# A change to a kernel

A Trainium2 kernel in raw Bass. Each change is traced through the code before it is run; then its result is given, and at the end why.

## The inputs

From the reference program:

~~~python
D_MODEL = 1024
BATCH = 1
SEQ = 512
DEPTH = 1
CHUNK = 64
Q_BLOCK = 128
SB_HEADS = 8
SB_HD = 64
SB_DIM = SB_HEADS * SB_HD
ML_HEADS = 4
ML_HD = 128
ML_DIM = ML_HEADS * ML_HD
CONV_W = 4
MEM_LEN = 256
MEM_HEADS = 4
MEM_HD = 128
MEM_DIM = MEM_HEADS * MEM_HD
N_BRANCH = 3
N_KEYS = 128
N_EXPERTS = N_KEYS * N_KEYS
PEER_HEADS = 8
PEER_QDIM = 256
PEER_HALF = PEER_QDIM // 2
PEER_TOPK = 16
PEER_BLOCK = 128
EPS = 1e-6
IN_COLS = 3 * SB_DIM + 3 * ML_DIM + 2 * ML_HEADS + ML_DIM + MEM_DIM + N_BRANCH * D_MODEL
kernel_name = "hybrid_stickbreak_mlstm_memxattn_peer"
_drawn_inputs = setup_inputs
def setup_inputs(seed: int = 0) -> dict:
    key = jax.random.key(seed)
    ks = jax.random.split(key, 26)
    def nrm(k, shape, scale):
        return jax.random.normal(k, shape, jnp.float32) * scale
    L = DEPTH
    return {
        "x": nrm(ks[0], (BATCH, SEQ, D_MODEL), 1.0),
        "mem": nrm(ks[1], (BATCH, MEM_LEN, D_MODEL), 1.0),
        "g_mix": 1.0 + nrm(ks[2], (L, D_MODEL), 0.1),
        "w_in": nrm(ks[3], (L, D_MODEL, IN_COLS), D_MODEL ** -0.5),
        "b_igate": nrm(ks[4], (L, ML_HEADS), 0.1),
        "b_fgate": 3.0 + nrm(ks[5], (L, ML_HEADS), 0.5),
        "conv_w": nrm(ks[6], (L, CONV_W, 2 * ML_DIM), 0.5),
        "conv_b": nrm(ks[7], (L, 2 * ML_DIM), 0.02),
        "ml_norm_g": 1.0 + nrm(ks[8], (L, ML_HD), 0.1),
        "mem_norm_g": 1.0 + nrm(ks[9], (L, D_MODEL), 0.1),
        "w_mem_kv": nrm(ks[10], (L, D_MODEL, 2 * MEM_DIM), D_MODEL ** -0.5),
        "q_norm_g": 1.0 + nrm(ks[11], (L, MEM_HD), 0.1),
        "k_norm_g": 1.0 + nrm(ks[12], (L, MEM_HD), 0.1),
        "w_sb_o": nrm(ks[13], (L, SB_DIM, D_MODEL), SB_DIM ** -0.5),
        "w_ml_o": nrm(ks[14], (L, ML_DIM, D_MODEL), ML_DIM ** -0.5),
        "w_mem_o": nrm(ks[15], (L, MEM_DIM, D_MODEL), MEM_DIM ** -0.5),
        "b_gate": nrm(ks[16], (L, N_BRANCH * D_MODEL), 0.1),
        "w_out": nrm(ks[17], (L, D_MODEL, D_MODEL), D_MODEL ** -0.5),
        "g_ffn": 1.0 + nrm(ks[18], (L, D_MODEL), 0.1),
        "w_peer_q": nrm(ks[19], (L, D_MODEL, PEER_HEADS * PEER_QDIM), D_MODEL ** -0.5),
        "peer_k1": nrm(ks[20], (L, PEER_HEADS, N_KEYS, PEER_HALF), PEER_HALF ** -0.5),
        "peer_k2": nrm(ks[21], (L, PEER_HEADS, N_KEYS, PEER_HALF), PEER_HALF ** -0.5),
        "peer_u": nrm(ks[22], (L, N_EXPERTS, D_MODEL), D_MODEL ** -0.5),
        "peer_v": nrm(ks[23], (L, N_EXPERTS, D_MODEL), 0.5),
    }
def setup_inputs(seed=0):
    import zlib
    import numpy as np
    out = dict(_drawn_inputs(seed))
    spreads = {}
    factors = {'b_igate': 64.0, 'conv_b': 3.348, 'q_norm_g': 3.16, 'k_norm_g': 3.259}
    for name, (base, spread) in spreads.items():
        noise = np.random.default_rng([zlib.crc32(name.encode()), seed]).standard_normal(out[name].shape)
        drawn = base * np.exp(spread * noise) if base else spread * noise
        out[name] = __import__('jax').numpy.asarray(drawn.astype(out[name].dtype))
    for name, factor in factors.items():
        out[name] = (out[name] * factor).astype(out[name].dtype)
    return out
~~~

## The kernel

This version passes the check below. Parts that the changes do not touch are left out, as marked.

~~~python
from contextlib import ExitStack
import concourse.bass as bass
import numpy as np
from concourse import mybir
F32 = mybir.dt.float32
F32R = mybir.dt.float32r
BF16 = mybir.dt.bfloat16
U32 = mybir.dt.uint32
ALU = mybir.AluOpType
ACT = mybir.ActivationFunctionType
AX = mybir.AxisListType
P = 128
T = 512
TT = T // P
D = 1024
KD = D // P
MEM = 256
MT = MEM // P
SBH, SBD = 8, 64
MLH = 4
NH = 4
HD = 128
BANK = 512
CAUSAL_AT = [0, 512, 1024, 896]
CAUSAL = 1280
EPS = 1e-6
HD_SCALE = HD ** -0.5
PH = 8
TOPK = 16
NKEYS = 128
NEG = -3.0e38
GT = 8
PAIR = 2
BLK = 32
NBLK = T // BLK
CH = 4
NCH = NKEYS // CH
# ... lines 38 to 43 stand in the diff
ITEMS = 102
PARTS = ((0, 0), (0, 1), (1, 0))
EXP_AFTER, TURN_AFTER = (10, 20, 30, 40), (20, 30, 40, 46)
C_MIX, C_MEM, C_FFN, C_BGATE, C_CONVW, C_CONVB, C_MLG, C_QG, C_KG, NCOLS = 0, 8, 16, 24, 48, 80, 88, 89, 90, 91
def at_least(eng, sem, value):
    if isinstance(value, int) and value <= 0:
        return
    eng.wait_ge(sem, value)
def build(nc, A, out, gates_dram, pre_dram, acts_dram):
    ctx = ExitStack()
    with ctx:
        def sb(name, cols, dt=F32, rows=P):
            return ctx.enter_context(nc.sbuf_tensor(name, [rows, cols], dt))
        def sem(name):
            return ctx.enter_context(nc.semaphore(name))
        ident = sb("ident", P)
        neg_tri = sb("neg_tri", P)
        neg_ones = sb("neg_ones", P)
        iota_top = sb("iota_top", TOPK)
        eps_col = sb("eps_col", 1)
        cols = sb("cols", NCOLS)
        qg_scaled = sb("qg_scaled", 1)
        bif = sb("bif", 2, rows=4)
        sums = sb("sums", 64)
        roots = sb("roots", 64)
        rstd = sb("rstd", 64)
        key_cols = sb("key_cols", 32)
        den = sb("den", 32)
        STORE = 52240
        place = {}
        def carve(name, at, size, dt=F32):
            assert at + size <= STORE, (name, at + size)
            with ExitStack() as held:
                if at:
                    held.enter_context(nc.sbuf_tensor("before_" + name, [P, at], F32))
                place[name] = held.enter_context(nc.sbuf_tensor(name, [P, size], dt))
            return place[name][:, :]
        def carve_r(name, at, size):
            return carve(name, at, size, F32R)
        xs = carve("xs", 0, 4096)
        mems = carve("mems", 4096, 2048)
        xT_r = carve_r("xT_r", 6144, 8192)
        w_raw = carve("w_raw", 14336, 4096)
        w_r = carve_r("w_r", 18432, 4096)
        projT = carve("projT", 22528, 8192)
        sb_v = carve("sb_v", 30720, 2048)
        ml_v = carve("ml_v", 32768, TT * MLH * (HD + 1))
        ml_o = carve("ml_o", 34832, 2048)
        mem_q = carve("mem_q", 36880, 2048)
        y_sbT = carve("y_sbT", 38928, 2048)
        y_mlT = carve("y_mlT", 40976, 2048)
        y_memT = carve("y_memT", 43024, 2048)
        rows = carve("rows", 40976, 4096)
        work = carve("work", 45072, 5120)
# ... lines 98 to 117 left out
        u_raw = [carve(f"uraw{s}", at, 1024) for s, at in enumerate((12288, 13312, 22528, 23552))]
        u_pairs = [carve_r(f"u_r{s}", at, 2048) for s, at in enumerate((24576, 10240, 18432, 20480))]
# ... lines 120 to 135 left out
        v_pairs = [carve_r(f"v_r{s}", at, 2048) for s, at in enumerate((28672, 30720, 32768, 24576))]
# ... lines 137 to 175 left out
        r_abs, r_f, r_lf, r_b, r_a, r_max, r_m, r_zero = (row(n) for n in range(8))
# ... lines 177 to 209 left out
        ps = ctx.enter_context(nc.psum_tensor("ps", [P, 8 * BANK], F32))
        def bank(b, n=1):
            return ps[:, b * BANK:(b + n) * BANK]
# ... lines 213 to 223 left out
        proj_out, n_out, pq_out, h_out = sem("proj_out"), sem("n_out"), sem("pq_out"), sem("h_out")
# ... lines 225 to 229 left out
        rows_made, thr_made, cols_turned, cols_out = sem("rows_made"), sem("thr_made"), sem("cols_turned"), sem("cols_out")
# ... lines 231 to 233 left out
        suffix_done, a_ready, a_masked, y_done, y_out = (
            sem("suffix_done"), sem("a_ready"), sem("a_masked"), sem("y_done"), sem("y_out"))
# ... lines 236 to 269 left out
        def _(pool):
# ... lines 271 to 310 left out
            low_ws(0, I_G + 2)
            mask_keep(0)
            low_ws(I_G + 2, 1)
            for h in range(SBH):
# ... lines 315 to 317 left out
                low_ws(I_G + 2 * h + 3, 2)
            for h in range(MLH):
                pool.wait_ge(w_ready, h + 1)
                keep_causal(lk[h % 2], False, w_masked)
                if h >= 1:
                    low_ws(I_G + 18 + h, 1)
            low_ws(I_G + 22, 4)
# ... lines 325 to 334 left out
        def _(sp):
# ... lines 336 to 345 left out
            with sp.Fori(1, (I_G + 2) // 4) as i:
                for s in range(4):
                    load_item(i * 4 + s, s)
            load_item(I_G + 2, 0)
            load_item(I_G + 3, 1)
            for m in range(24):
                load_item(I_G + m + 4, (I_G + m) % 4)
# ... lines 353 to 355 left out
            sp.wait_ge(my_done, NH)
# ... lines 357 to 448 left out
        def _(pe):
            def turn(dst, src, rows_=P):
                return pe.transpose(dst, src, ident[0:rows_, 0:rows_])
# ... lines 452 to 455 left out
                for k in range(KD):
                    if landed is not None:
                        pe.wait_ge(landed, k + 1)
                    for ww, wa in PARTS:
                        ins = pe.matmul(bank(b), wr4[:, s, ww, k * P:(k + 1) * P], act[:, wa, k, :],
                                        start=k == 0 and ww + wa == 0, stop=k == KD - 1 and ww == 1)
                ins.then_inc(item_done, 1)
            def n_item(n, s, j, b0, act, tiles, landed=None):
                take_item(n)
                for k in range(2):
                    if landed is not None:
                        pe.wait_ge(landed, (2 * j + k) // 2 + 1)
                    for t in range(tiles):
                        for ww, wa in PARTS:
                            ins = pe.matmul(bank(b0 + t), act[:, wa, 2 * j + k, t * P:(t + 1) * P],
                                            wr4[:, s, ww, k * BANK:(k + 1) * BANK],
                                            start=j == 0 and k == 0 and ww + wa == 0,
                                            stop=j == 3 and k == 1 and ww == 1, skip_group_check=True)
                ins.then_inc(item_done, 1)
            pe.wait_ge(const_set, CONSTS)
            pe.wait_ge(const_made, 3)
            pe.wait_ge(scaled, TT)
            for k in range(KD):
                for i in range(TT):
                    ins = turn(bank(k)[:, i * P:(i + 1) * P], xs3[:, i, k * P:(k + 1) * P])
                ins.then_inc(turned, 1)
            for n in range(4):
                t_item(n, n % 2, n, xr4, landed=xT_out if n == 0 else None)
            pe.wait_ge(scaled, TT + MT)
            for k in range(KD):
                for i in range(MT):
                    ins = turn(bank(4 + k // 2)[:, (k % 2 * MT + i) * P:(k % 2 * MT + i + 1) * P],
                               mems3[:, i, k * P:(k + 1) * P])
                ins.then_inc(turned, 1)
            with pe.Fori(1, I_IF // 4) as i:
                for s in range(4):
                    pe.wait_ge(proj_out, i * 4 + (s - 3))
                    t_item(i * 4 + s, s % 2, s, xr4)
            for g in range(2):
                pe.wait_ge(proj_out, I_IF - 3 + g)
                t_item(I_IF + g, g, g, xr4)
            for b in range(4):
                if b == 0:
                    pe.wait_ge(memT_out, KD)
                elif b == 1:
                    pe.wait_ge(proj_out, I_IF)
                    pe.wait_ge(rows_made, 1)
                elif b >= 2:
                    pe.wait_ge(n_out, (b - 1) * TT)
                for j in range(4):
                    n = I_N + 4 * b + j
                    n_item(n, n % 2, j, 4 * (1 - b % 2), xr4, TT)
            pe.wait_ge(n_out, 3 * TT)
            for b in range(2):
# ... lines 510 to 523 stand in the diff
                return ps[:, at:at + T - q0 * P]
            def part(buf, kt, q0=None, q1=TT):
                q0 = kt if q0 is None else q0
                return buf[:, CAUSAL_AT[kt] + (q0 - kt) * P:CAUSAL_AT[kt] + (q1 - kt) * P]
            def sb_scores(h):
                at_least(pe, a_ready, h - 1)
                r = slice(SBD * (h % 2), SBD * (h % 2) + SBD)
                for kt in range(TT):
                    ins = pe.matmul(causal(h % 2, kt), projT3[r, 4 + h // 2, kt * P:(kt + 1) * P],
                                    projT3[r, h // 2, kt * P:T], start=kt != 3, stop=False, skip_group_check=True)
                ins.then_inc(z_ready, 1)
            def sb_suffix(h):
                pe.wait_ge(keep_masked, h + 1)
                for kt in range(TT):
                    for k2 in range(kt, TT):
                        ins = pe.matmul(causal(h % 2, kt, k2), neg_tri[:, :] if k2 == kt else neg_ones[:, :],
                                        part(lk[h % 2], k2), start=False, stop=k2 == TT - 1, skip_group_check=True)
                ins.then_inc(suffix_done, 1)
            def sb_values(h):
                pe.wait_ge(a_masked, h + 1)
                at_least(pe, y_out, h - 1)
                r = slice(SBD * (h % 2), SBD * (h % 2) + SBD)
                for kt in range(TT):
                    ins = pe.matmul(bank(6)[r, kt * P:T], sb_v3[:, kt, h * SBD:(h + 1) * SBD],
                                    part(aw[h % 2], kt), start=kt == 0, stop=kt == TT - 1)
                ins.then_inc(y_done, 1)
            def gate_item(m):
                at_least(pe, pre_out, m)
                n = I_G + m
                t_item(n, n % 2, 7, xr4)
            sb_scores(0)
# ... lines 555 to 563 stand in the diff
            sb_values(SBH - 1)
            pe.wait_ge(silu_done, 8)
            pe.wait_ge(sel_made, 2)
            pe.wait_ge(y_out, SBH)
            def ml_scores(h):
                at_least(pe, num_out, h - 1)
                at_least(pe, d_ready, h)
                pe.matmul(bank(6), sel3[:, h, :], r_max, start=True, stop=True)
                for kt in range(TT):
                    ins = pe.matmul(causal(h % 2, kt), projT3[:, 12 + h, kt * P:(kt + 1) * P],
                                    projT3[:, 8 + h, kt * P:T], start=kt != 3, stop=True, skip_group_check=True)
                ins.then_inc(s_ready, 1)
            def ml_values(h):
                pe.wait_ge(w_masked, h + 1)
                for t in range(TT):
                    at = (h % 2 * 3 + t // 2) * BANK + (t % 2) * (HD + 1)
                    for kt in range(t + 1):
                        ins = pe.matmul(ps[:, at:at + HD + 1], part(lk[h % 2], kt, t, t + 1), ml_v4[:, kt, h, :],
                                        start=kt == 0, stop=kt == t)
                ins.then_inc(num_done, 1)
            ml_scores(0)
            ml_scores(1)
            gate_item(17)
            for h in range(MLH):
                ml_values(h)
                if h + 2 < MLH:
                    ml_scores(h + 2)
                gate_item(18 + h)
            pe.wait_ge(qk_normed, 1)
            pe.wait_ge(num_out, MLH)
            for h in range(NH):
                for t in range(TT):
                    ins = turn(bank(h)[:, t * P:(t + 1) * P], mem_q3[:, t, h * HD:(h + 1) * HD])
                ins.then_inc(qkT_done, 1)
            for h in range(NH):
                for t in range(MT):
                    ins = turn(bank(4 + h // 2)[:, (h % 2 * MT + t) * P:(h % 2 * MT + t + 1) * P],
                               mem_k3[:, t, h * HD:(h + 1) * HD])
            ins.then_inc(qkT_done, 1)
            gate_item(22)
            pe.wait_ge(qkT_out, NH + 1)
            def mem_scores(h):
                at_least(pe, mexp_ready, h - 1)
                for t in range(TT):
                    at = (h % 2) * 2 * BANK + t * MEM
                    ins = pe.matmul(ps[:, at:at + MEM], mem_qT3[:, h, t * P:(t + 1) * P], mem_kT3[:, h, :],
# ... lines 610 to 620 stand in the diff
                    for t in range(TT):
# ... lines 622 to 627 stand in the diff
                    ins = pe.matmul(bank(6), mem_v3[:, m, h * HD:(h + 1) * HD], probsT[:, h % 2, m, :],
                                    start=m == 0, stop=m == MT - 1)
                ins.then_inc(my_done, 1)
            pe.wait_ge(ml_normed, 1)
            pe.wait_ge(mexp_ready, NH)
            for h in range(MLH):
                for t in range(TT):
                    ins = turn(bank(h)[:, t * P:(t + 1) * P], y_ml4[:, t, h, :])
                ins.then_inc(mlT_done, 1)
            def branch(b):
                pe.wait_ge(y_lo, b + 1)
                for i in range(4):
                    n, b0 = I_BR + i, (4 + 2 * i) % 8
                    take_item(b * 4 + n)
                    if isinstance(b, int) and b == 0:
                        pe.wait_ge(*((mpT_out, NH), (my_out, NH), (mlT_out, 2), (mlT_out, MLH))[i])
                    else:
                        pe.wait_ge(br_used, b * 8 + (2 * i - 6))
                    for e in range(2):
                        for k in range(4):
                            for ww, wa in PARTS:
                                at = (wa * 4 + k) * T
                                act = y_r[:, at:at + T] if isinstance(b, int) else y_r[:, bass.ds(b * 8 * T + at, T)]
                                ins = pe.matmul(bank(b0 + e), wr4[:, n % 2, ww, (e * 4 + k) * P:(e * 4 + k + 1) * P],
                                                act, start=k == 0 and ww + wa == 0, stop=k == 3 and ww == 1)
                    ins.then_inc(item_done, 1)
            branch(0)
            with pe.Fori(1, 3) as b:
                branch(b)
            pe.wait_ge(gated, 24)
            for b in range(2):
                for j in range(4):
                    n = I_OUT + 4 * b + j
                    n_item(n, n % 2, j, 4 * b, gr4, TT, landed=m_lo if b == 0 else None)
            pe.wait_ge(h_normed, 1)
            for k in range(KD):
                for i in range(TT):
                    ins = turn(bank(k)[:, i * P:(i + 1) * P], hs3[:, i, k * P:(k + 1) * P])
                ins.then_inc(hT_done, 1)
            def key_scores(g, s):
                pe.wait_ge(pq_out, g + 1)
                at_least(pe, score_out, g - 1)
                for t in range(TT):
                    ins = pe.matmul(bank(4 + s % 2)[:, t * P:(t + 1) * P], qryT3[:, s, t * P:(t + 1) * P],
                                    keysT3[:, g, :] if isinstance(g, int) else keysT[:, bass.ds(g * NKEYS, NKEYS)],
                                    start=True, stop=True)
                ins.then_inc(score_done, 1)
            pe.wait_ge(keys_in, 16)
            for n in range(4):
                if n:
                    pe.wait_ge(hT_out, n + 1)
                t_item(I_PQ + n, n % 2, n, hr4, landed=hT_out if n == 0 else None)
                if n:
                    key_scores(n - 1, n - 1)
# ... lines 682 to 687 left out
            def turn_lists(t):
                pe.wait_ge(list_ready, t + 1)
                at_least(pe, list_out, t)
                for n in range(3):
                    ins = turn(bank(2)[:, n * P:(n + 1) * P], lists[t % 2].out[:, n, :])
# ... lines 693 to 723 left out
            def gate_group(g, s):
                pe.wait_ge(oh_ready, g + 1)
                at_least(pe, gate_out, g - 1)
                for q in range(GT):
                    for w in range(2):
                        at = (2 + 4 * s) * BANK + q * P
                        ins = pe.matmul(ps[:, at:at + P], ohb[:, 3 * s, q // PAIR, :, q % PAIR],
# ... lines 731 to 733 left out
            def gate_blocks(j):
                for i in range(16):
                    gate_group(j * 16 + i, i % 2)
                    at, end = 12 * i, 12 * i + 12
                    while at < end:
                        m = at // 16
                        upto = min(end, 16 * m + 16)
                        up(j * PER_BLOCK + (N_TOP + m), m % 4, at - 16 * m, upto - 16 * m)
                        at = upto
# ... lines 743 to 761 left out
        def _(act):
# ... lines 763 to 802 left out
            link(act.activation(r_abs, r_abs, ACT.Exp, scale=-1.0))
            act.activation(r_abs, r_abs, ACT.Ln, bias=1.0).then_inc(if_ln, 1)
            for b in range(4):
                for j in range(4):
                    n = I_N + 4 * b + j + 2
                    high_w(n, n % 4)
                    if j >= 2:
                        g = 2 * b + j - 2
                        act.wait_ge(conv_done, g + 1)
                        act.activation(projT3[:, 8 + g, :], conv_out[:, g % 2, :], ACT.Silu).then_inc(silu_done, 1)
            for n in range(I_KV + 2, I_G + 2):
                high_w(n, n % 4)
            act.wait_ge(n_out, 3 * TT)
            act.activation(ml_o, ml_o, ACT.Sigmoid).then_inc(sig_o, 1)
            act.wait_ge(rows_made, 1)
            act.activation(r_m, r_m, ACT.Exp, scale=-1.0).then_inc(thr_made, 1)
            act.wait_ge(qk_squared, 1)
            act.activation(roots[:, S_Q:S_ML], sums[:, S_Q:S_ML], ACT.Sqrt, bias=eps_col[:, :],
                           scale=1.0 / HD).then_inc(qk_rooted, 1)
            def region(s):
                return ps[:, s * 3 * BANK:s * 3 * BANK + CAUSAL]
            def ln_part(h):
                act.wait_ge(z_ready, h + 1)
                at_least(act, suffix_done, h - 1)
                link(act.activation(lk[h % 2], region(h % 2), ACT.Abs))
                link(act.activation(lk[h % 2], lk[h % 2], ACT.Exp, scale=-1.0))
                act.activation(lk[h % 2], lk[h % 2], ACT.Ln, bias=1.0).then_inc(ln_ready, 1)
            def high_ws(*ns):
                for n in ns:
                    high_w(n, n % 4)
            ln_part(0)
            high_ws(I_G + 2)
            for h in range(SBH):
                act.wait_ge(suffix_done, h + 1)
                at_least(act, y_done, h - 1)
                act.activation(aw[h % 2], region(h % 2), ACT.Exp).then_inc(a_ready, 1)
                if h + 1 < SBH:
                    ln_part(h + 1)
                high_ws(I_G + 2 * h + 3, I_G + 2 * h + 4)
            for h in range(MLH):
                act.wait_ge(d_ready, h + 1)
                act.activation(lk[h % 2], lk[h % 2], ACT.Exp, scale=-1.0).then_inc(e_ready, 1)
                if h >= 1:
                    high_ws(I_G + 18 + h)
            high_ws(I_G + 22, I_G + 23)
            act.wait_ge(ml_squared, 1)
            act.activation(roots[:, S_ML:S_H], sums[:, S_ML:S_H], ACT.Sqrt, bias=eps_col[:, :],
                           scale=1.0 / HD).then_inc(ml_rooted, 1)
            act.wait_ge(qk_normed, 1)
            for h in range(NH):
                act.wait_ge(qkT_done, h + 1)
                act.activation(mem_qT3[:, h, :], bank(h), ACT.Copy, scale=qg_scaled[:, 0:1]).then_inc(qkT_out, 1)
            act.wait_ge(qkT_done, NH + 1)
            act.activation(mem_kT, bank(4, 2), ACT.Copy, scale=cols[:, C_KG:C_KG + 1]).then_inc(qkT_out, 1)
# ... lines 857 to 863 stand in the diff
                    at = (h % 2) * 2 * BANK + t * MEM
                    d = 8 + (h % 2) * 4 + t
# ... lines 866 to 877 stand in the diff
            act.wait_ge(mlT_out, MLH)
            act.activation(y_r[:, 4096:6144], y_mlT, ACT.Copy).then_inc(y_hi, 1)
            act.wait_ge(my_out, NH)
            act.wait_ge(y_lo, 2)
            act.activation(y_r[:, 8192:10240], y_memT, ACT.Copy).then_inc(y_hi, 1)
            with act.Fori(0, 3) as b:
                for i in range(4):
                    act.wait_ge(pre_back[i], b * 16 + 16)
                    act.activation(gate_s3[:, i, :], gate_s3[:, i, :], ACT.Sigmoid).then_inc(sig_done, 1)
                    high_w(b * 4 + (I_BR + i + 2), (I_BR + i + 2) % 4)
            act.wait_ge(gated, 24)
            for q in range(4):
                act.activation(merged_r[:, q * D:(q + 1) * D], mergedT[:, q * D:(q + 1) * D], ACT.Copy).then_inc(m_hi, 1)
            for n in range(I_OUT + 2, I_PQ + 2):
                high_w(n, n % 4)
            for t in range(TT):
                act.wait_ge(h_out, TT + t + 1)
                link(act.activation(junk, h3[:, t, :], ACT.Square, accum_out=sums[:, S_H + t:S_H + t + 1]))
            act.activation(roots[:, S_H:S_H + TT], sums[:, S_H:S_H + TT], ACT.Sqrt, bias=eps_col[:, :],
                           scale=1.0 / D).then_inc(h_rooted, 1)
            for k in range(KD):
                act.wait_ge(hT_done, k + 1)
                g_ = cols[:, C_FFN + k:C_FFN + k + 1]
                act.activation(hr4[:, 0, k, :], bank(k), ACT.Copy, scale=g_).then_inc(hT_hi, 1)
            def score_copy(g, s):
                act.wait_ge(score_done, g + 1)
                at_least(act, score_used, g - 1)
                act.activation(sc3[:, s % 2, :], bank(4 + s % 2), ACT.Copy).then_inc(score_out, 1)
            def queries(i, last=False):
                for s in range(4):
                    act.wait_ge(item_done, i * 4 + (I_PQ + s + 1))
                    at_least(act, score_done, i * 4 + (s - 3))
                    act.activation(qryT3[:, s, :], bank(s), ACT.Copy).then_inc(pq_out, 1)
                    if not last or s < 2:
                        high_w(i * 4 + (I_PQ + s + 2), (I_PQ + s + 2) % 4)
                    if not (isinstance(i, int) and i == 0 and s == 0):
                        score_copy(i * 4 + (s - 1), s - 1)
            queries(0)
            with act.Fori(1, 3) as i:
                queries(i)
            def high_u(n, s):
                act.wait_ge(u_in[s], (n - s) * 4 + 16 if isinstance(n, int) else n * 4 + (16 - 4 * s))
                at_least(act, u_done, n - 3)
                act.activation(u2[s][:, 0, :], u_raw[s], ACT.Copy, scale=KEEP).then_inc(u_hi, 1)
            def gelu(n, s):
                act.wait_ge(u_done, n + 1)
                if not isinstance(n, int) or n >= 4:
                    act.wait_ge(act_stored[s], (n - s) * 4 if isinstance(n, int) else n * 4 - 4 * s)
                act.activation(as3[:, s, :], bank(s % 2), ACT.Gelu).then_inc(gelu_done, 1)
            queries(3, last=True)
            high_u(0, 0)
            score_copy(15, 15)
            def gate_exp(t):
                act.wait_ge(cand_top, t + 1)
# ... lines 932 to 978 left out
        def _(dve):
# ... lines 980 to 1003 left out
                src = bank(4 + k // 2)[:, k % 2 * MEM:(k % 2 + 1) * MEM]
                dve.tensor_scalar(mr4[:, 0, k, :], src, g_, None, ALU.mult).then_inc(memT_hi, 1)
                dve.wait_ge(memT_hi, k + 1)
                dve.scalar_tensor_tensor(out=mr4[:, 1, k, :], in0=src, scalar=g_,
                                         in1=mr4[:, 0, k, :].bitcast(F32), op0=ALU.mult,
                                         op1=ALU.subtract).then_inc(memT_out, 1)
            def conv(g):
                dve.wait_ge(proj_out, 8 + g + 1)
                at_least(dve, silu_done, g - 1)
                x_, y_ = projT3[:, 8 + g, :], conv_out[:, g % 2, :]
                w = [cols[:, C_CONVW + g * 4 + k:C_CONVW + g * 4 + k + 1] for k in range(4)]
                link(dve.tensor_scalar(y_, x_, w[3], cols[:, C_CONVB + g:C_CONVB + g + 1], ALU.mult, ALU.add))
                for k in range(3):
                    lag = 3 - k
                    ins = dve.scalar_tensor_tensor(out=y_[:, lag:T], in0=x_[:, 0:T - lag], scalar=w[k],
                                                   in1=y_[:, lag:T], op0=ALU.mult, op1=ALU.add)
                    if k < 2:
                        link(ins)
                ins.then_inc(conv_done, 1)
            dve.wait_ge(if_ln, 1)
            dve.memset(r_zero, 0.0)
            link(dve.tensor_scalar(r_f, bank(1)[0:4, :], bif[:, 1:2], 0.0, ALU.add, ALU.min))
            link(dve.tensor_tensor(r_lf, r_f, r_abs, ALU.subtract))
            link(dve.tensor_tensor_scan(r_b, r_lf, r_zero, 0.0, ALU.add, ALU.add))
            link(dve.scalar_tensor_tensor(out=r_a, in0=bank(0)[0:4, :], scalar=bif[:, 0:1], in1=r_b,
                                          op0=ALU.add, op1=ALU.subtract))
            link(dve.tensor_tensor_scan(r_max, r_a, r_a, 0.0, ALU.max, ALU.max))
            dve.tensor_tensor(r_m, r_b, r_max, ALU.add).then_inc(rows_made, 1)
            natural = [sb_v3, None, ml_o3, mem_q3]
            for b in range(4):
                conv(2 * b)
                conv(2 * b + 1)
                dve.wait_ge(item_done, I_N + 4 * b + 4)
                for t in range(TT):
                    src = bank(4 * (1 - b % 2) + t)
                    if b == 1:
                        ins = dve.tensor_copy(ml_v4[:, t, :, 0:HD], src.rearrange("p (h c) -> p h c", c=HD))
                    else:
                        ins = dve.tensor_copy(natural[b][:, t, :], src)
                    ins.then_inc(n_out, 1)
            for t in range(TT):
                dve.wait_ge(item_done, I_KV + 4 * (t // MT) + 4)
                dst = mem_k3 if t < MT else mem_v3
                dve.tensor_copy(dst[:, t % MT, :], bank(4 + t)).then_inc(n_out, 1)
            dve.wait_ge(n_out, 5 * TT)
            dve.tensor_tensor(qk_squares[:, 0:2048], mem_q, mem_q, ALU.mult)
            link(dve.tensor_tensor(qk_squares[:, 2048:3072], mem_k, mem_k, ALU.mult))
            dve.tensor_reduce(sums[:, S_Q:S_ML], qk_squares.rearrange("p (g c) -> p g c", c=HD), AX.X,
                              ALU.add).then_inc(qk_squared, 1)
            dve.wait_ge(qk_rooted, 1)
            link(dve.reciprocal(rstd[:, S_Q:S_ML], roots[:, S_Q:S_ML]))
            def spread(col, n, m):
                return col.unsqueeze(2).broadcast_to([P, n, m])
            q_ = mem_q.rearrange("p (g c) -> p g c", c=HD)
# ... lines 1058 to 1065 stand in the diff
                dve.wait_ge(ln_ready, h + 1)
                dve.scalar_tensor_tensor(out=lk[h % 2], in0=region(h % 2), scalar=0.0, in1=lk[h % 2],
                                         op0=ALU.max, op1=ALU.add).then_inc(keep_ready, 1)
            def take_y(h):
                r = slice(SBD * (h % 2), SBD * (h % 2) + SBD)
                dve.wait_ge(y_done, h + 1)
                dve.tensor_copy(yT[0][r, h // 2, :], bank(6)[r, :]).then_inc(y_out, 1)
            def take_gate(m):
                dve.wait_ge(item_done, I_G + m + 1)
                at_least(dve, pre_stored[m % 2], m // 2 * 16)
                dve.tensor_scalar(pre_stage[:, (m % 2) * T:(m % 2 + 1) * T], bank(7),
                                  cols[:, C_BGATE + m:C_BGATE + m + 1], None, ALU.add).then_inc(pre_out, 1)
# ... lines 1078 to 1083 stand in the diff
                if h >= 1:
                    take_y(h - 1)
                take_gate(2 * h + 2)
            take_y(SBH - 1)
            def decay(h):
                dve.wait_ge(s_ready, h + 1)
                at_least(dve, num_done, h - 1)
                for kt in range(TT):
                    ins = dve.tensor_scalar(lk[h % 2][:, CAUSAL_AT[kt]:CAUSAL_AT[kt] + T - kt * P],
                                            bank(6)[:, kt * P:T],
                                            key_cols[:, kt * 4 + h:kt * 4 + h + 1], 0.0, ALU.subtract, ALU.max)
                ins.then_inc(d_ready, 1)
            def weigh(h):
                dve.wait_ge(e_ready, h + 1)
                dve.scalar_tensor_tensor(out=lk[h % 2], in0=region(h % 2), scalar=HD_SCALE, in1=lk[h % 2],
                                         op0=ALU.mult, op1=ALU.mult).then_inc(w_ready, 1)
            def divide(h):
                dve.wait_ge(num_done, h + 1)
                base = h % 2 * 3 * BANK
                d_ = ps[:, base:base + 2 * BANK].rearrange("p (a b) -> p a b", b=BANK)[:, :, HD:2 * HD + 2:HD + 1]
                m_ = key_cols[:, 16 + h:32:4].rearrange("p (a b) -> p a b", b=2)
                o_ = den[:, 0:4].rearrange("p (a b) -> p a b", b=2)
                link(dve.scalar_tensor_tensor(out=o_, in0=d_, scalar=-1.0, in1=m_, op0=ALU.mult, op1=ALU.max))
                link(dve.tensor_tensor(o_, o_, d_, ALU.max))
                link(dve.reciprocal(den[:, 4:8], den[:, 0:4]))
                for t in range(TT):
                    at = (h % 2 * 3 + t // 2) * BANK + (t % 2) * (HD + 1)
                    ins = dve.tensor_scalar(y_ml4[:, t, h, :], ps[:, at:at + HD], den[:, 4 + t:5 + t], None, ALU.mult)
                ins.then_inc(num_out, 1)
            decay(0)
            decay(1)
            weigh(0)
            weigh(1)
            take_gate(17)
            for h in range(MLH):
                divide(h)
                if h + 2 < MLH:
                    decay(h + 2)
                    weigh(h + 2)
                take_gate(18 + h)
            dve.wait_ge(num_out, MLH)
            link(dve.tensor_tensor(squares, y_ml, y_ml, ALU.mult))
            dve.tensor_reduce(sums[:, S_ML:S_H], squares.rearrange("p (g c) -> p g c", c=HD), AX.X,
                              ALU.add).then_inc(ml_squared, 1)
            dve.wait_ge(ml_rooted, 1)
            link(dve.reciprocal(rstd[:, S_ML:S_H], roots[:, S_ML:S_H]))
            y_ = y_ml.rearrange("p (g c) -> p g c", c=HD)
            link(dve.tensor_tensor(y_, y_, spread(rstd[:, S_ML:S_H], 16, HD), ALU.mult))
            dve.wait_ge(sig_o, 1)
            dve.tensor_tensor(y_ml, y_ml, ml_o, ALU.mult).then_inc(ml_normed, 1)
# ... lines 1134 to 1152 stand in the diff
                                  y_r[:, b * 4096:b * 4096 + 2048].bitcast(F32), ALU.subtract).then_inc(y_lo, 1)
            dve.wait_ge(m_zero, 1)
            with dve.Fori(0, 3) as b:
                for i in range(4):
                    dve.wait_ge(item_done, b * 4 + (I_BR + i + 1))
                    dve.wait_ge(sig_done, b * 4 + (i + 1))
                    for e in range(2):
                        g = 2 * i + e
                        g_, m_ = gate_s3[:, i, e * T:(e + 1) * T], mergedT3[:, g, :]
                        dve.tensor_tensor(g_, bank((4 + g) % 8), g_, ALU.mult).then_inc(br_used, 1)
                    for e in range(2):
                        g = 2 * i + e
                        g_, m_ = gate_s3[:, i, e * T:(e + 1) * T], mergedT3[:, g, :]
                        dve.wait_ge(br_used, b * 8 + (g + 1))
                        dve.tensor_tensor(m_, m_, g_, ALU.add).then_inc(gated, 1)
            for q in range(4):
                dve.wait_ge(m_hi, q + 1)
                dve.tensor_tensor(merged_r[:, 4096 + q * D:4096 + (q + 1) * D], mergedT[:, q * D:(q + 1) * D],
                                  merged_r[:, q * D:(q + 1) * D].bitcast(F32), ALU.subtract).then_inc(m_lo, 1)
            dve.wait_ge(xa_in, 16)
            for b in range(2):
                dve.wait_ge(item_done, I_OUT + 4 * b + 4)
                for t in range(TT):
                    c_ = slice(b * BANK, (b + 1) * BANK)
                    dve.tensor_tensor(h3[:, t, c_], bank(4 * b + t), xa3[:, t, c_], ALU.add).then_inc(h_out, 1)
            dve.wait_ge(h_rooted, 1)
            link(dve.reciprocal(rstd[:, S_H:S_H + TT], roots[:, S_H:S_H + TT]))
            for t in range(TT):
                ins = dve.tensor_scalar(hs3[:, t, :], h3[:, t, :], rstd[:, S_H + t:S_H + t + 1], None, ALU.mult)
            ins.then_inc(h_normed, 1)
            for k in range(KD):
                g_ = cols[:, C_FFN + k:C_FFN + k + 1]
                dve.wait_ge(hT_hi, k + 1)
                dve.scalar_tensor_tensor(out=hr4[:, 1, k, :], in0=bank(k), scalar=g_, in1=hr4[:, 0, k, :].bitcast(F32),
                                         op0=ALU.mult, op1=ALU.subtract).then_inc(hT_out, 1)
            for k in range(KD):
                dve.wait_ge(hT_out, k + 1)
                dve.scalar_tensor_tensor(out=x2[:, k, :], in0=hr4[:, 1, k, :].bitcast(F32), scalar=SPREAD,
                                         in1=hr4[:, 0, k, :].bitcast(F32), op0=ALU.mult,
                                         op1=ALU.add).then_inc(x2_made, 1)
            def top16(vals, idx, width, src, src2):
                n = len(vals)
                def at(x, g):
                    return x[:, g * width:(g + 1) * width]
                for g in range(n):
                    ins = dve.max(vals[g][:, 0:8], at(src, g))
                link(ins)
                for g in range(n):
                    dve.max_index(idx[g][:, 0:8], vals[g][:, 0:8], at(src, g))
                    ins = dve.match_replace(at(src2, g), vals[g][:, 0:8], at(src, g), NEG)
                link(ins)
                for g in range(n):
                    ins = dve.max(vals[g][:, 8:16], at(src2, g))
                link(ins)
                for g in range(n):
                    ins = dve.max_index(idx[g][:, 8:16], vals[g][:, 8:16], at(src2, g))
# ... lines 1209 to 1384 left out
~~~

## The check

Each version is built for the chip and then run in the instruction-level simulator with its race detector on. The run must end, and the outputs must be finite and agree with the reference within bounds. A version can fail by a data race, a semaphore race, a deadlock, NaN or inf, wrong values, a read of memory that it has not written, or a refusal by the build. The simulator fills memory that was never written with NaN and refuses most reads of bytes that still belong to an earlier tile. The race detector takes semaphore waits and drains, with what follows from them, as order. Queue order serves between TensorE's matmuls and transposes, except in the row-tile case below; on another engine it does not order a compute instruction's write after an earlier compute instruction's read, whatever the distance. It also counts as data races, when nothing orders them, two engines on one PSUM bank and 32-partition quadrant, reads included; two matmuls from different row tiles of one tiling mode into one bank and quadrant; and two Pool instructions in which different Q7 cores both read or both write the same 16 partitions, the cores being counted from each operand's start partition. A wait on an engine's compute instruction covers its earlier compute instructions. Most reads of SBUF or PSUM bytes last written under another tensor's name are refused, padding included.

## Change 1, to the kernel above

~~~diff
--- before.py
+++ after.py
@@ -38,6 +38,7 @@
 RING, N_PRE = 0, NKEYS
 N_TOP, PER_BLOCK = 48, 12
 N_GATE = N_TOP + PER_BLOCK * (NBLK // 4)
+ROWS_AT = 3
 SPREAD = 128.0
 KEEP = 1.0 - 1.0 / SPREAD
 I_T, I_IF, I_N, I_KV, I_G, I_BR, I_OUT, I_PQ = 0, 16, 18, 34, 42, 66, 78, 86
@@ -510,14 +511,15 @@
                 for j in range(4):
                     n = I_KV + 4 * b + j
                     n_item(n, n % 2, j, 4 + MT * b, mr4, MT)
-            pe.wait_ge(thr_made, 1)
-            pe.wait_ge(n_out, 4 * TT)
-            for i, r in enumerate((r_a, r_m)):
-                for t in range(TT):
-                    ins = turn(bank(2)[:, (i * TT + t) * 4:(i * TT + t) * 4 + 4], r[:, t * P:(t + 1) * P], 4)
-            ins.then_inc(cols_turned, 1)
-            pe.wait_ge(cols_out, 1)
             pe.wait_ge(n_out, 5 * TT)
+            def turn_rows():
+                pe.wait_ge(thr_made, 1)
+                pe.wait_ge(y_out, ROWS_AT - 1)
+                for i, r in enumerate((r_a, r_m)):
+                    for t in range(TT):
+                        at = (i * TT + t) * 4
+                        ins = turn(bank(6)[:, at:at + 4], r[:, t * P:(t + 1) * P], 4)
+                ins.then_inc(cols_turned, 1)
             def causal(s, kt, q0=None):
                 q0 = kt if q0 is None else q0
                 at = s * 3 * BANK + CAUSAL_AT[kt] + (q0 - kt) * P
@@ -555,9 +557,13 @@
             gate_item(0)
             for h in range(SBH):
                 sb_suffix(h)
+                if h == ROWS_AT:
+                    turn_rows()
                 if h + 1 < SBH:
                     sb_scores(h + 1)
                 gate_item(2 * h + 1)
+                if h == ROWS_AT:
+                    pe.wait_ge(cols_out, 1)
                 if h >= 1:
                     sb_values(h - 1)
                 gate_item(2 * h + 2)
@@ -610,11 +616,9 @@
                                     start=True, stop=True)
                 ins.then_inc(ms_ready, 1)
             mem_scores(0)
+            mem_scores(1)
+            gate_item(23)
             for h in range(NH):
-                if h + 1 < NH:
-                    mem_scores(h + 1)
-                if h == 0:
-                    gate_item(23)
                 pe.wait_ge(mp_ready, h + 1)
                 at_least(pe, mpT_out, h)
                 for m in range(MT):
@@ -622,6 +626,8 @@
                         ins = turn(bank(4 + m)[:, t * P:(t + 1) * P],
                                    probs[h % 2][:, t * MEM + m * P:t * MEM + (m + 1) * P])
                 ins.then_inc(mpT_done, 1)
+                if h + 2 < NH:
+                    mem_scores(h + 2)
                 pe.wait_ge(mpT_out, h + 1)
                 at_least(pe, my_out, h)
                 for m in range(MT):
@@ -857,7 +863,7 @@
             act.wait_ge(y_out, SBH)
             act.activation(y_r[:, 0:2048], y_sbT, ACT.Copy).then_inc(y_hi, 1)
             high_ws(I_G + 24)
-            for h in range(NH):
+            def mem_exp(h):
                 act.wait_ge(mmax_ready, h + 1)
                 at_least(act, mpT_done, h - 1)
                 for t in range(TT):
@@ -866,12 +872,16 @@
                     ins = act.activation(probs[h % 2][:, t * MEM:(t + 1) * MEM], ps[:, at:at + MEM], ACT.Exp,
                                          bias=den[:, (h % 2) * 4 + t:(h % 2) * 4 + t + 1], accum_out=den[:, d:d + 1])
                 ins.then_inc(mexp_ready, 1)
+            mem_exp(0)
+            mem_exp(1)
+            high_ws(I_G + 25)
+            for h in range(NH):
                 act.wait_ge(mpT_done, h + 1)
                 at_least(act, my_done, h - 1)
                 act.activation(probsT[:, h % 2, :, :], bank(4, 2).rearrange("p (m t) -> p m t", t=T),
                                ACT.Copy).then_inc(mpT_out, 1)
-                if h == 0:
-                    high_ws(I_G + 25)
+                if h + 2 < NH:
+                    mem_exp(h + 2)
             for h in range(MLH):
                 act.wait_ge(mlT_done, h + 1)
                 act.activation(yT[1][:, h, :], bank(h), ACT.Copy, scale=cols[:, C_MLG:C_MLG + 1]).then_inc(mlT_out, 1)
@@ -1058,8 +1068,6 @@
             k_ = mem_k.rearrange("p (g c) -> p g c", c=HD)
             dve.tensor_tensor(q_, q_, spread(rstd[:, S_Q:S_K], 16, HD), ALU.mult)
             dve.tensor_tensor(k_, k_, spread(rstd[:, S_K:S_ML], 8, HD), ALU.mult).then_inc(qk_normed, 1)
-            dve.wait_ge(cols_turned, 1)
-            dve.tensor_copy(key_cols[:, :], bank(2)[:, 0:32]).then_inc(cols_out, 1)
             def region(s):
                 return ps[:, s * 3 * BANK:s * 3 * BANK + CAUSAL]
             def keep(h):
@@ -1078,6 +1086,9 @@
             keep(0)
             take_gate(0)
             for h in range(SBH):
+                if h == ROWS_AT:
+                    dve.wait_ge(cols_turned, 1)
+                    dve.tensor_copy(key_cols[:, :], bank(6)[:, 0:32]).then_inc(cols_out, 1)
                 take_gate(2 * h + 1)
                 if h + 1 < SBH:
                     keep(h + 1)
@@ -1134,19 +1145,29 @@
             take_gate(22)
             dve.wait_ge(y_hi, 1)
             dve.tensor_tensor(y_r[:, 2048:4096], y_sbT, y_r[:, 0:2048].bitcast(F32), ALU.subtract).then_inc(y_lo, 1)
-            for h in range(NH):
+            def mem_max(h):
                 n4 = (h % 2) * 4
                 dve.wait_ge(ms_ready, h + 1)
                 dve.tensor_reduce(den[:, n4:n4 + 4], ps[:, (h % 2) * 2 * BANK:(h % 2 + 1) * 2 * BANK].rearrange(
                     "p (t m) -> p t m", m=MEM), AX.X, ALU.max, negate=True).then_inc(mmax_ready, 1)
-                if h == 0:
-                    take_gate(23)
+            def mem_share(h):
+                n4 = (h % 2) * 4
                 dve.wait_ge(mexp_ready, h + 1)
                 link(dve.reciprocal(den[:, 16 + n4:20 + n4], den[:, 8 + n4:12 + n4]))
                 p_ = probs[h % 2].rearrange("p (t m) -> p t m", m=MEM)
                 dve.tensor_tensor(p_, p_, spread(den[:, 16 + n4:20 + n4], 4, MEM), ALU.mult).then_inc(mp_ready, 1)
+            mem_max(0)
+            mem_max(1)
+            mem_share(0)
+            mem_share(1)
+            take_gate(23)
+            for h in range(NH):
+                if h + 2 < NH:
+                    mem_max(h + 2)
                 dve.wait_ge(my_done, h + 1)
                 dve.tensor_copy(yT[2][:, h, :], bank(6)).then_inc(my_out, 1)
+                if h + 2 < NH:
+                    mem_share(h + 2)
             for b in (1, 2):
                 dve.wait_ge(y_hi, b + 1)
                 dve.tensor_tensor(y_r[:, b * 4096 + 2048:(b + 1) * 4096], (y_sbT, y_mlT, y_memT)[b],
~~~

### Trace

1. Hunks in order.
- `ROWS_AT = 3` added.
- PE: the row transposes leave bank 2 and become `turn_rows` into bank 6; waits on `thr_made`, `n_out` 16 and `cols_out` leave that place, and `n_out` 20 stays.
- PE head loop: `turn_rows()` after `sb_suffix(3)`, and a `cols_out` wait before `sb_values(2)`.
- PE memory attention: `mem_scores(0)`, `mem_scores(1)`, `gate_item(23)`, then `mem_scores(h + 2)` after the transposes of h.
- ACT: `mem_exp` split out, running two heads ahead; `high_ws(I_G + 25)` after `mem_exp(1)`.
- DVE: the `key_cols` copy moves to h == 3 and reads bank 6.
- DVE: `mem_max` and `mem_share` split, two heads ahead; they touch `den`, `probs`, banks 0-3.

2. Does PE lose an order with the removed waits? `sb_scores(0)` writes region 0, columns 0 to 1279, banks 0-2. The N items used banks 4-7, 0-3, 4-7, 0-3 and the KV items banks 4-5 and 6-7. `n_out` reaches 16 after the N copies and 20 after the KV copies. `pe.wait_ge(n_out, 5 * TT)` covers all of them, and bank 2 no longer has a column reader.

3. Removed waits also reached ACT through `z_ready`. Could `ln_part(0)` write `lk[0]` over bytes that earlier work still reads, if the scratch is shared? DVE's reduce over `qk_squares` ends in `qk_squared`, and ACT waits for that before its Sqrt. ACT's own Silu reads come before `high_w` of items 36 to 43. The waits inside `take_item` and `high_w` are left out; the item matmuls must follow the weight splits they read, so PE's item 41 would follow ACT's later work. The printed lines show no lost edge, though the scratch layout is left out.

4. Bank 6 at h = 3. PE has issued `sb_values(0)` at h = 1 and `sb_values(1)` at h = 2. `turn_rows` waits `y_out` >= 2, which `take_y(0)` and `take_y(1)` supply, so both reads are over. Region 1 spans columns 1536 to 2815, banks 3-5; gates use bank 7. Bank 6 is therefore free.

5. Written extent: `at = (i * TT + t) * 4` gives 0, 4, ..., 28, each four columns over 128 partitions. DVE copies `bank(6)[:, 0:32]`, exactly that. All eight transposes have the same four source rows, so no second row tile enters. Then PE waits `cols_out` 1 before `sb_values(2)`, whose kt = 0 matmul has `start` set and covers columns 0 to 511. The Trainium skill's PSUM page says such a matmul clears the bank's bits in the quadrants it writes, and overwrites, so the transposed columns leave nothing behind there.

6. Are the sources still alive at h = 3? `r_a` and `r_m` lie in `rows`, from 40976 to 45071. `take_y` writes `y_sbT`, 38928 to 40975, just below. `y_mlT` and `y_memT` overlap `rows` but are written after `mlT_done` and `my_done`. `r_max` from the same area is read even later, in `ml_scores`. `thr_made` covers the Exp on `r_m`, and that Exp followed `rows_made`.

7. Can the new handshake cycle? DVE at h = 2 runs take_gate(5), keep(3), take_y(1), take_gate(6), then waits `cols_turned`. PE at h = 2 runs suffix(2), scores(3), gate 5, values(1), gate 6. `sb_suffix(3)` wants `keep_masked` 4, which follows keep(3), already issued on DVE. `turn_rows` wants `y_out` 2, also earlier. After the transposes, gate 7 needs `pre_out` 7, given by take_gate(6). Nothing before `cols_turned` needs DVE's h = 3 work.

8. `key_cols` is read by `decay(0)` on the engine that wrote it. The Vector page of the Trainium skill says queue order does not make that read safe. `decay(0)` waits `s_ready` 1, though, and PE reached `ml_scores(0)` after its `cols_out` wait; the semaphore chain closes it.

9. Memory attention, first trips. PE: scores(0) in banks 0-1, scores(1) in banks 2-3; `qkT_out` 5 frees both. DVE: max(0), max(1), share(0), share(1), take_gate(23). ACT: exp(0), exp(1), `high_ws(67)`. Exp needs `mmax_ready` 1 and 2, shares need `mexp_ready` 1 and 2. `gate_item(23)` needs `pre_out` 23, from take_gate(22), and items up to 65 were split earlier. If item 67 must wait for item 65's slot, gate 23 needs nothing from ACT after exp(1).

10. Middle trips. PE h = 0: `mp_ready` 1, transposes to banks 4-5, scores(2) after `mexp_ready` 1, `mpT_out` 1, values, `my_done` 1. ACT copies, then exp(2) wants `mmax_ready` 3. DVE runs max(2) on `ms_ready` 3, takes y(0), then share(2) on `mexp_ready` 3. PE h = 1: `mp_ready` 2 is present, scores(3) wants `mexp_ready` 2, present; values(1) want `mpT_out` 2 and `my_out` 1. ACT exp(3) wants `mmax_ready` 4, and max(3) follows share(2). At h = 2 and 3 no further scores are issued, and `mp_ready` 3 and 4 come from share(2) and share(3). No cycle.

11. Are reused bytes ordered?
- max(2) writes `den[0:4]`, read by exp(0): `ms_ready` 3 follows PE's wait on `mexp_ready` 1.
- exp(2) writes `den[8:12]`, read by share(0): `mmax_ready` 3 comes after share(0) on DVE.
- share(2) writes `den[16:20]`, read by share(0)'s multiply on the same engine: `my_done` 1 follows PE's `mp_ready` 1.
- max(1) writes `den[4:8]`, read by `divide(3)`: DVE waited `num_out` 4.
- exp(2) and exp(3) rewrite `probs` after `mpT_done` 1 and 2; `probsT` waits `my_done` h - 1.

12. Banks: max(2) reads 0-1 while ACT may read 4-5; max(3) reads 2-3 while exp(2) has finished, since share(2) waited for it. Scores(3) waits exp(1). The `mlT` transposes wait `mexp_ready` 4. Branch 0 in banks 6-7 waits `my_out` 4, which follows take_gate(23). The earlier first write of `probs[1]` is behind `mmax_ready` 2, after DVE's ML work; its placement is left out.

13. The riskiest access is the transpose into bank 6 between two heads' values. `pe.wait_ge(y_out, ROWS_AT - 1)` closes its front and `pe.wait_ge(cols_out, 1)` its back. Arithmetic is unchanged, and the two-deep pipeline is bounded by existing counts. The remaining doubt is the hidden layout. The forecast is a pass.

Verdict before the run: it passes the check (chance of passing: 88 in 100).

### Result

The version passed the check. It also gave the right result on a Trainium2 chip.

## Why change 1 passed

A near version failed with a data race:

~~~text
PsumBankConflict: PSUM bank conflict (core 0): Activation READ(ps) and the earlier PE WRITE(ps) both use PSUM bank 2, partitions 0-31, and nothing orders them: the earlier instruction is PE instruction #1134 and engine Activation is only synchronized with PE instructions through #1126.
Prior Instruction I-2566 :  PE Matmult out=[dt.float32@ps_set+1308:[[4096, 128], [1, 4]]] in=[dt.float32@ident_set:[[128, 4], [1, 4]], dt.float32@rows_set+3456:[[4096, 4], [1, 128]]] start_tensor_calc=True stop_tensor_calc=True is_transpose=True tile_size=(32, 128) tile_position=(0, 0)  update:S[cols_turned]++1
[cut]
~~~

From that version to this one:

~~~diff
--- before.py
+++ after.py
@@ -39,5 +39,5 @@
 N_TOP, PER_BLOCK = 48, 12
 N_GATE = N_TOP + PER_BLOCK * (NBLK // 4)
-ROWS_AT = 2
+ROWS_AT = 3
 SPREAD = 128.0
 KEEP = 1.0 - 1.0 / SPREAD
@@ -515,8 +515,9 @@
             def turn_rows():
                 pe.wait_ge(thr_made, 1)
+                pe.wait_ge(y_out, ROWS_AT - 1)
                 for i, r in enumerate((r_a, r_m)):
                     for t in range(TT):
-                        at = 256 + (i * TT + t) * 4
-                        ins = turn(bank(2)[:, at:at + 4], r[:, t * P:(t + 1) * P], 4)
+                        at = (i * TT + t) * 4
+                        ins = turn(bank(6)[:, at:at + 4], r[:, t * P:(t + 1) * P], 4)
                 ins.then_inc(cols_turned, 1)
             def causal(s, kt, q0=None):
@@ -559,9 +560,9 @@
                 if h == ROWS_AT:
                     turn_rows()
-                elif h == ROWS_AT + 1:
-                    pe.wait_ge(cols_out, 1)
                 if h + 1 < SBH:
                     sb_scores(h + 1)
                 gate_item(2 * h + 1)
+                if h == ROWS_AT:
+                    pe.wait_ge(cols_out, 1)
                 if h >= 1:
                     sb_values(h - 1)
@@ -1088,5 +1089,5 @@
                 if h == ROWS_AT:
                     dve.wait_ge(cols_turned, 1)
-                    dve.tensor_copy(key_cols[:, :], bank(2)[:, 256:288]).then_inc(cols_out, 1)
+                    dve.tensor_copy(key_cols[:, :], bank(6)[:, 0:32]).then_inc(cols_out, 1)
                 take_gate(2 * h + 1)
                 if h + 1 < SBH:
~~~

The riskiest new access is the row transpose placed between two heads. In this version it writes `bank(6)`, whose only other users in the head loop are `sb_values` on PE, and `take_y` and the `key_cols` copy on DVE. `pe.wait_ge(y_out, ROWS_AT - 1)` waits for count 2, so the reads of heads 0 and 1 are over before the first transpose; `pe.wait_ge(cols_out, 1)` stands before `sb_values(2)`, so the DVE copy is over before the bank is rewritten.

The near version put the transposes in bank 2 at column 256, with `ROWS_AT = 2`. Region 0 is columns 0 to 1279, so its last 256 columns are the first half of bank 2: other bytes, same bank. At h = 2 `sb_suffix(2)` had just raised `suffix_done`, and ACT's `act.activation(aw[h % 2], region(h % 2), ACT.Exp)` reads region 0 after waits on that count and on `y_done` 1, and PE raises both before the transposes. The message names an Activation read and the `cols_turned` transpose in bank 2; that the read is this Exp is likely. The rule, from the PSUM skill page and the message, is that two engines on one bank and quadrant need an order even at disjoint columns. Moving to bank 6 removes the sharing with ACT.

The trace in hindsight. The forecast was right. Steps 4 and 5 decided it: bank 6 lies outside both regions, `y_out` 2 frees it, and `cols_out` guards the rewrite. Step 4 gives region 1 as banks 3-5, which recounts (columns 1536 to 2815).

Step 7 says "Nothing before `cols_turned` needs DVE's h = 3 work", which holds: `sb_suffix(3)` needs keep(3), issued on DVE at h = 2.

Steps 3 and 12 rested on left-out scratch layout, and steps 3 and 9 on left-out waits in `take_item` and `high_w`; the pass settles those doubts for the checker, and the chip gave the right result in its run.

To carry over. When a small PSUM result is moved into a running pipeline, list which engines read or write that whole bank and quadrant at that moment, not only the columns used, and find the semaphore on each side.
